# A change to a kernel

A Trainium2 kernel in raw Bass. Each change is traced through the code before it is run; then its result is given, and at the end why.

## The inputs

From the reference program:

~~~python
D_MODEL = 1024
BATCH = 1
SEQ = 256
DEPTH = 1
CHUNK = 64
EPS = 1e-6
A_HEADS = 16
A_HEAD_DIM = 64
A_WIDTH = A_HEADS * A_HEAD_DIM
LEFT_CHUNKS = 8
BAND = (LEFT_CHUNKS + 1) * CHUNK
REL_CLIP = 128
SSM_INNER = 2 * D_MODEL
SSM_HEAD_DIM = 64
SSM_HEADS = SSM_INNER // SSM_HEAD_DIM
SSM_GROUPS = 4
SSM_HPG = SSM_HEADS // SSM_GROUPS
SSM_STATE = 128
CONV_WIDTH = 4
CONV_CH = SSM_INNER + 2 * SSM_GROUPS * SSM_STATE
DT_MIN = 0.001
DT_MAX = 0.1
MEM_LEN = 256
X_HEADS = 4
X_HEAD_DIM = 256
X_WIDTH = X_HEADS * X_HEAD_DIM
N_BRANCH = 3
IN_SPLITS = (
    A_WIDTH,
    2 * A_WIDTH,
    3 * A_WIDTH,
    3 * A_WIDTH + SSM_INNER,
    3 * A_WIDTH + SSM_INNER + CONV_CH,
    3 * A_WIDTH + SSM_INNER + CONV_CH + SSM_HEADS,
    3 * A_WIDTH + SSM_INNER + CONV_CH + SSM_HEADS + X_WIDTH,
)
IN_COLS = 3 * A_WIDTH + SSM_INNER + CONV_CH + SSM_HEADS + X_WIDTH + N_BRANCH * D_MODEL
N_EXPERTS = 32
TOP_K = 4
D_EXPERT = D_MODEL
SWIGLU_LIMIT = 7.0
SWIGLU_ALPHA = 1.702
~~~

The reference program's inputs, by name, type and shape:

~~~text
x: float32 [1, 256, 1024]
mem: float32 [1, 256, 1024]
norm_mix: float32 [1, 1024]
w_in: float32 [1, 1024, 12320]
a_q_gain: float32 [1, 64]
a_k_gain: float32 [1, 64]
a_rel_bias: float32 [1, 16, 257]
conv_w: float32 [1, 4, 3072]
conv_b: float32 [1, 3072]
dt_bias: float32 [1, 32]
a_log: float32 [1, 32]
d_skip: float32 [1, 32]
ssm_norm: float32 [1, 2048]
norm_mem: float32 [1, 1024]
w_mem_kv: float32 [1, 1024, 2048]
x_q_gain: float32 [1, 256]
x_k_gain: float32 [1, 256]
w_br_a: float32 [1, 1024, 1024]
w_br_b: float32 [1, 2048, 1024]
w_br_c: float32 [1, 1024, 1024]
w_out: float32 [1, 1024, 1024]
norm_ffn: float32 [1, 1024]
w_router: float32 [1, 1024, 32]
b_router: float32 [1, 32]
w_gate: float32 [1, 32, 1024, 1024]
b_gate: float32 [1, 32, 1024]
w_up: float32 [1, 32, 1024, 1024]
b_up: float32 [1, 32, 1024]
w_down: float32 [1, 32, 1024, 1024]
b_down: float32 [1, 32, 1024]
~~~

## The kernel

This version passes the check below. Parts that the changes do not touch are left out, as marked.

~~~python
from contextlib import ExitStack
import concourse.bass as bass
from concourse import mybir
P = 128
F32 = mybir.dt.float32
F32R = mybir.dt.float32r
BF16 = mybir.dt.bfloat16
I32 = mybir.dt.int32
U32 = mybir.dt.uint32
ALU = mybir.AluOpType
ACT = mybir.ActivationFunctionType
AX = mybir.AxisListType.X
EPS = 1e-6
D = 1024
T = 256
TT = T // P
KC = D // P
NB = 512
# ... lines 19 to 29 left out
EXPERTS, TOP_K = 32, 4
BLK = 64
PASSES = T // BLK
# ... lines 33 to 47 left out
QUARTERS = 4
UNITS = QUARTERS * len(BLOCKS)
# ... lines 50 to 61 left out
GEMM = block_groups()
GEMM_AT = {g: n for n, g in enumerate(GEMM)}
HEADS = [("a", h) for h in range(A_HEADS)] + [("x", h) for h in range(X_HEADS)]
def first(name, i=0):
    return QUARTERS * BLOCK_AT[(name, i)]
def block_end(name, i):
    return first(name, 2 * i + 1 if name == "bb" else i) + QUARTERS
def schedule():
    extra = [[] for _ in range(UNITS + 2)]
    def at(w, *step):
        extra[w].append(step)
    for n, (name, i) in enumerate(BLOCKS):
        if name == "bb":
# ... lines 75 to 81 stand in the diff
        w = first("xbc", i)
        at(w + 5, "conv", 2 * i)
# ... lines 84 to 91 left out
    for part in range(5):
# ... lines 93 to 124 left out
    for c2 in range(4):
# ... lines 126 to 133 left out
    at(first("bc", 1), "mergedT", 0)
    at(first("wo", 0) + 1, "mergedT", 1)
# ... lines 136 to 145 stand in the diff
        s.append(("gemm", name, i, w % QUARTERS, w))
        if w + SPLITS - 1 < UNITS:
# ... lines 148 to 153 left out
def misc_index():
    at, n = {}, 0
    for step in SCHED:
        at[step] = n
# ... lines 158 to 164 stand in the diff
def values_end(m):
    return MISC_AT[("values", m) + HEADS[m]] + 1
def ssm_end(u):
    return MISC_AT[("ssm", u, u // TT, u % TT)] + 1 + u % TT
def hybrid_block_kernel(nc, x, mem, g_mix, w_in, w_dt, a_gains, rel_rev, conv_w, conv_b, dt_bias, a_log, d_skip,
                        g_ssm, g_mem, w_mem_kv, x_gains, w_br_a, w_br_b, w_br_c, w_out, norm_ffn, w_router,
                        b_router, w_gate, b_gate, w_up, b_up, w_down, b_down, bias_dram, out):
    with ExitStack() as ctx:
        def sb(name, shape, dt=F32):
            return ctx.enter_context(nc.sbuf_tensor(name, shape, dt))
        sems = {}
        def sem(name):
            if name not in sems:
                sems[name] = ctx.enter_context(nc.semaphore(name))
            return sems[name]
        REGION = 2048
        N_REGIONS = 14
# ... lines 182 to 189 left out
        S = placed("regions", [P, N_REGIONS + 7, REGION], F32, 0)
# ... lines 191 to 193 left out
        def by_token(i):
            return S[:, i].rearrange("p (t d) -> p t d", t=TT)
        def by_channel(i):
            return S[:, i].rearrange("p (c t) -> p c t", c=KC)
        def split_pair(hi, lo):
            return [SR[:, r].rearrange("p (c t) -> p c t", c=KC) for r in (hi, lo)]
        x_sb, xn = by_token(0), by_token(7)
# ... lines 201 to 219 left out
        qx_raw, kx_raw, vx = by_token(12), by_token(13), by_token(2)
        kxT, qxT = by_channel(3), by_channel(6)
# ... lines 222 to 229 stand in the diff
        bias_parts = placed("bias_parts", [P, 3, D], BF16, WEIGHTS_END)
        sig = sb("sig", [P, TT, NB])
        ident = sb("ident", [P, P])
        upto = sb("upto", [P, P])
        after = sb("after", [P, P])
# ... lines 235 to 244 stand in the diff
        cb_sb = sb("cb_sb", [P, CONV_T])
        head_rows = sb("head_rows", [P, 4, SSM_HEADS])
        wdt_sb = S[:, 9, 0:KC * SSM_HEADS].rearrange("p (c h) -> p c h", c=KC)
        wr_sb = sb("wr_sb", [P, KC, EXPERTS])
        craw = sb("craw", [P, 2, 2, T + TAPS])
        work = sb("work", [P, 4, NB])
        tmp = sb("tmp", [P, 2, NB])
        cbm = sb("cbm", [P, 2, 384])
        stat = sb("stat", [P, 256])
# ... lines 254 to 257 left out
        sums = stat[:, 196:200].rearrange("p (b t) -> p b t", b=2)
        ss_m, rs_m = stat[:, 200:202], stat[:, 202:204]
        ss_y = stat[:, 49:57]
# ... lines 261 to 267 stand in the diff
        idxf = stat[:, 88:104].rearrange("p (t k) -> p t k", t=TT)
        e4 = stat[:, 104:112].rearrange("p (t k) -> p t k", t=TT)
        s4 = stat[:, 112:114]
        root_in, root_out = stat[:, 128:160], stat[:, 160:192]
        idx8 = sb("idx8", [P, TT, 8], U32)
        npass_i = sb("npass_i", [1, 1], I32)
        upto_r = sb("upto_r", [P, P], F32R)
        ones_r = sb("ones_r", [P, P], F32R)
        chosen_r = sb("chosen_r", [P, TT, EXPERTS], F32R)
# ... lines 277 to 282 left out
        logits = rt[:, 0].rearrange("p (t e) -> p t e", t=TT)
        wts = rt[:, 1].rearrange("p (t e) -> p t e", t=TT)
        part = rt[:, 2].rearrange("p (t e) -> p t e", t=TT)
        chosen = chosen_r[:].bitcast(F32)
        g_sb, u_sb, sg_sb, gu_sb = (work[:, k] for k in range(4))
        act_sb, actT = tmp[:, 0], tmp[:, 1].rearrange("p (c j) -> p c j", c=4)
        yb, xgT = sig[:, 0], sig[:, 1].rearrange("p (c j) -> p c j", c=KC)
        spare = craw[:].rearrange("p a b t -> p (a b t)")
        pick = sb("pick", [P, BLK], BF16)
        hot = spare[:, 64:64 + TT * BLK].rearrange("p (t j) -> p t j", t=TT)
# ... lines 293 to 295 left out
        NPAD = PASSES * EXPERTS + 1
        place4 = tables[:, 0:TT * NPAD].rearrange("p (t i) -> p t i", t=TT)
        weight4 = tables[:, 260:260 + TT * PASSES * EXPERTS].rearrange("p (t i) -> p t i", t=TT)
        picks = tables[:, 520:520 + PASSES * EXPERTS]
        matches = work[:, 2, 0:TT * TOP_K * EXPERTS].rearrange("p (t k e) -> p t k e", t=TT, k=TOP_K)
        matched = work[:, 3, 0:TT * TOP_K * EXPERTS].rearrange("p (t k e) -> p t k e", t=TT, k=TOP_K)
        ps = ctx.enter_context(nc.psum_tensor("ps", [P, 8, NB], F32))
# ... lines 303 to 308 stand in the diff
        bias_landed = [sem(f"bias_landed{k}") for k in range(4)]
        hi_ready, lo_ready, lo_ready_pool = sem("rounded"), sem("rest_by_vector"), sem("rest_by_pool")
        unit_used = sem("quarter_used")
# ... lines 312 to 315 left out
        e_used = [sem(f"expert_used{k}") for k in range(SLOTS)]
# ... lines 317 to 322 stand in the diff
        def quarter(w):
            m = w // 2
            return halves[:, m % HALVES, 2 * (w % 2):2 * (w % 2) + 2], splits[:, w % SPLITS, 0], splits[:, w % SPLITS, 1]
# ... lines 326 to 338 left out
        def interleaved(v):
            return v.rearrange("q (p c) -> q c p", c=4)
# ... lines 341 to 346 left out
        def _(sp):
# ... lines 348 to 368 left out
            for m in range(2 * len(BLOCKS)):
# ... lines 370 to 377 left out
                if m == 2 * BLOCK_AT[("gc", 0)]:
                    sp.wait_ge(unit_used, first("mv", 1) + 4)
                    expert_load(0, 0)
                    sp.wait_ge(misc_ready, values_end(A_HEADS + X_HEADS - 1))
                    expert_load(0, 1)
                if m == 2 * BLOCK_AT[("bc", 1)]:
                    sp.wait_ge(unit_used, first("ba", 1) + 4)
                    expert_load(0, 2)
# ... lines 386 to 392 stand in the diff
                if m == 2 * BLOCK_AT[("wo", 0)]:
# ... lines 394 to 396 left out
            sp.wait_ge(lo_ready, UNITS - pool_rests(UNITS))
            sp.wait_ge(lo_ready_pool, pool_rests(UNITS))
# ... lines 399 to 411 left out
            sp.wait_ge(sem("passes_known"), 1)
# ... lines 413 to 424 left out
        def _(pool):
# ... lines 426 to 436 left out
            small = sem("small_landed")
            pool.dma_start(cw_sb[:], conv_w).then_inc(small, 16)
            pool.dma_start(cb_sb[:], conv_b).then_inc(small, 16)
            pool.dma_start(wdt_sb, w_dt.rearrange("(c p) n -> p c n", p=P)).then_inc(small, 16)
            pool.dma_start(gmem_sb[:], g_mem).then_inc(small, 16)
# ... lines 442 to 451 stand in the diff
                    w = step[1]
                    raw, hi, lo = quarter(w)
                    pool.wait_ge(hi_ready, w + 1)
                    pool.tensor_tensor(lo, raw, hi.bitcast(F32), ALU.subtract).then_inc(lo_ready_pool, 1)
                elif kind == "xdt":
# ... lines 457 to 467 left out
                    if part < 4 and part % 2 == 0:
                        ins = pool.tensor_tensor(heads(xdt[t]), heads(xs[t]), by_head(dt_sb[:, t]), ALU.mult)
                    elif part < 4:
                        pool.wait_ge(sem("xdt_ready"), 5 * half + part)
                        ins = pool.tensor_tensor(heads(xs[t]), heads(xs[t]), by_head(head_rows[:, 2]), ALU.mult)
                    else:
                        pool.wait_ge(exp_taken, 1)
                        pool.wait_ge(sem("xdt_ready"), 5 * half + 1)
                        ins = pool.tensor_tensor(heads(fx), heads(xdt[0]), by_head(decays[:, 0]), ALU.mult)
# ... lines 477 to 492 left out
        def _(act):
            roots = [0]
            def root(width):
                roots[0] += 1
                act.wait_ge(sem("variance"), roots[0])
                act.activation(root_out[:, 0:width], root_in[:, 0:width], ACT.Sqrt).then_inc(sem("root_ready"), 1)
# ... lines 499 to 512 left out
            for step in SCHED:
# ... lines 514 to 549 left out
                elif kind == "take" and step[1] == "wo":
                    i = step[2]
                    cols = slice(i * NB, (i + 1) * NB)
# ... lines 553 to 560 stand in the diff
                    name, i = step[1:]
                    cols = slice(i * NB, (i + 1) * NB)
# ... lines 563 to 660 left out
                elif kind == "ssm":
                    u, g, t = step[1:]
                    act.wait_ge(sem("gated"), u + 1)
                    if u:
# ... lines 665 to 679 stand in the diff
                with act.Fori(0, EXPERTS) as e:
                    i = b * EXPERTS + e
                    act.wait_ge(sem("g_ready"), i + 1)
                    act.activation(sg_sb, g_sb, ACT.Sigmoid, scale=ALPHA).then_inc(sem("sg_ready"), 1)
                    act.wait_ge(sem("hot_wT_ready"), i + 1)
                    act.activation(hot_wT, ps[:, D_BANK, 0:T].rearrange("p (t j) -> p t j", t=TT),
                                   ACT.Copy).then_inc(sem("scatter_ready"), 1)
# ... lines 687 to 695 stand in the diff
            def link(ins):
                chain[0] += 1
                ins.then_inc(sem("vector_chain"), 1)
                dve.wait_ge(sem("vector_chain"), chain[0])
            misc = [0]
            roots = [0]
            def group():
# ... lines 703 to 724 stand in the diff
            rstd(rs_x, ss_x, D)
# ... lines 726 to 731 left out
            for step in SCHED:
                kind = step[0]
                if kind in ("yT", "memT"):
                    pair, gain = (ybT, gssm_sb) if kind == "yT" else (memT, gmem_sb)
                    for k in range(MISC_GROUPS[kind]):
                        b = group()
                        dve.wait_ge(sem(kind + "_rounded"), 2 * (MISC_GROUPS[kind] * step[1] + k) + 2)
                        for j in range(2):
                            c = 2 * (MISC_GROUPS[kind] * step[1] + k) + j
                            ins = dve.scalar_tensor_tensor(out=pair[1][:, c], in0=ps[:, b, j * T:(j + 1) * T],
# ... lines 742 to 745 left out
                                ins.then_inc(sem("vector_chain"), 1)
                                dve.wait_ge(sem("vector_chain"), chain[0])
# ... lines 748 to 823 left out
                        dve.tensor_reduce(mx[:, t:t + 1], sc[:, lo:hi], AX, ALU.max).then_inc(sem("vector_chain"), 1)
                    dve.wait_ge(sem("vector_chain"), chain[0])
# ... lines 826 to 871 left out
                                ins.then_inc(sem("vector_chain"), 1)
                        dve.wait_ge(sem("vector_chain"), chain[0])
# ... lines 874 to 917 left out
                        .then_inc(sem("vector_chain"), 1)
                    dve.tensor_tensor(cbm[:, g % 2, P:2 * P], ps[:, b, 2 * P:3 * P], upto[:], ALU.mult)\
                        .then_inc(sem("vector_chain"), 1)
                    dve.tensor_copy(cbm[:, g % 2, 2 * P:3 * P], ps[:, b, P:2 * P]).then_inc(misc_taken, 1)
                    dve.wait_ge(sem("vector_chain"), chain[0])
# ... lines 923 to 948 left out
                elif kind == "bias":
# ... lines 950 to 953 left out
                    else:
                        dve.wait_ge(sem("bias_split"), 5 * n + turn)
                    if turn % 2 == 0:
                        ins = dve.tensor_copy(cut, raw)
                    else:
                        col = EXPERTS * (turn // 2 + 1) - 1
# ... lines 960 to 965 stand in the diff
                    for t in range(TT):
                        v = xs[t].rearrange("p (g d) -> p g d", d=GW)
                        dve.tensor_tensor(v, v, ss_y[:, t * GROUPS:(t + 1) * GROUPS].unsqueeze(2)
                                          .to_broadcast([P, GROUPS, GW]), ALU.mult).then_inc(sem("y_normed"), 1)
                elif kind == "take" and step[1] == "wo":
                    i = step[2]
# ... lines 972 to 990 stand in the diff
                    for h in range(2):
                        cols = slice(i * NB, (i + 1) * NB)
                        src = tmp[:, br % 2]
                        if (name, i) == ("bc", 1):
                            n = GEMM_AT[(name, i, h)]
                            dve.wait_ge(unit_used, block_end(name, i))
# ... lines 997 to 1008 left out
                        else:
                            link(dve.tensor_tensor(src, src, sig[:, h], ALU.mult))
# ... lines 1011 to 1073 stand in the diff
                with dve.Fori(0, EXPERTS // ROUND) as j_:
                    j = b_ * (EXPERTS // ROUND) + j_
# ... lines 1076 to 1081 stand in the diff
                            dve.tensor_scalar(hot_w[:, t], iota2[:], place4[:, t, bass.ds(i, 1)],
                                              weight4[:, t, bass.ds(i, 1)], ALU.is_equal, ALU.mult)\
                                .then_inc(sem("hot_w_ready"), 1)
                        dve.wait_ge(sem("gather_ready"), i + 1)
# ... lines 1086 to 1094 left out
                        dve.wait_ge(sem("u_ready"), i + 1)
                        dve.wait_ge(sem("gu_ready"), i + 1)
# ... lines 1097 to 1102 stand in the diff
                for h in range(2):
                    dve.wait_ge(sem("sums_ready"), 2 * t + h + 1)
                    cols = slice(h * NB, (h + 1) * NB)
# ... lines 1106 to 1108 left out
        def _(pe):
            misc = [0]
            def group():
                n = misc[0]
                misc[0] += 1
                if n >= 3:
                    pe.wait_ge(misc_taken, n - 2)
                return MISC_BANKS[n % 3]
# ... lines 1117 to 1120 left out
            def turn(dst, src):
                return pe.transpose(dst, src, ident[:])
            def by_columns(src, c2):
                b = group()
                for j in range(2):
                    for t in range(TT):
                        last = turn(ps[:, b, j * T + t * P:j * T + (t + 1) * P],
                                    src(t)[:, (2 * c2 + j) * P:(2 * c2 + j + 1) * P])
                last.then_inc(misc_ready, 1)
            def three_passes(out, lhs, rhs, start, stop):
# ... lines 1131 to 1136 stand in the diff
                kind = step[0]
# ... lines 1138 to 1142 left out
                elif kind == "gemm":
# ... lines 1144 to 1153 left out
                    if needs:
                        pe.wait_ge(misc_taken, MISC_AT[needs] + MISC_GROUPS[needs[0]])
                    if w < QUARTERS:
# ... lines 1157 to 1163 stand in the diff
                            if name == "xbc":
                                for j in range(2):
                                    cols = slice((2 * h + j) * P, (2 * h + j + 1) * P)
# ... lines 1167 to 1169 left out
                            else:
                                kk = k + KC * (i % 2) if name == "bb" else k
# ... lines 1172 to 1178 stand in the diff
                    name = step[1]
# ... lines 1180 to 1269 left out
                elif kind == "ssm":
# ... lines 1271 to 1283 left out
                    last.then_inc(misc_ready, 1)
                elif kind == "yT":
                    pe.wait_ge(sem("y_normed"), TT)
# ... lines 1287 to 1326 stand in the diff
                    for h in range(2):
                        rows = slice(64 * h, 64 * h + 64)
                        last = pe.matmul(ps[:, ACC[2 * t + h], :], hot_wT[rows, t], yb[rows], start=False, stop=False,
# ... lines 1330 to 1342 stand in the diff
                with pe.Fori(0, EXPERTS // ROUND) as j_:
# ... lines 1344 to 1350 stand in the diff
                            pe.wait_ge(e_landed[slot], (j * TURNS + turns + 1) * 16)
                            for c in range(KC // 2):
                                for h in range(2):
                                    last = pe.matmul(ps[64 * h:64 * h + 64, bank, :], xgT[:, k % 2 * 4 + c],
                                                     eslots[slot][:, c, h * NB:(h + 1) * NB],
                                                     start=(k % 2 == 0 and c == 0), stop=(k % 2 == 1 and c == 3),
# ... lines 1357 to 1362 stand in the diff
                                              start=False, stop=False, skip_group_check=True)
# ... lines 1364 to 1372 left out
                        pe.wait_ge(sem("hot_ready"), i * TT + 2 * TT)
# ... lines 1374 to 1394 left out
    src = {k: np.asarray(v) for k, v in inputs.items()}
# ... lines 1396 to 1423 left out
~~~

## The check

Each version is built for the chip and then run in the instruction-level simulator with its race detector on. The run must end, and the outputs must be finite and agree with the reference within bounds. A version can fail by a data race, a semaphore race, a deadlock, NaN or inf, wrong values, a read of memory that it has not written, or a refusal by the build. The simulator fills memory that was never written with NaN and refuses most reads of bytes that still belong to an earlier tile. The race detector takes semaphore waits and drains, with what follows from them, as order. Queue order serves between TensorE's matmuls and transposes, except in the row-tile case below; on another engine it does not order a compute instruction's write after an earlier compute instruction's read, whatever the distance. It also counts as data races, when nothing orders them, two engines on one PSUM bank and 32-partition quadrant, reads included; two matmuls from different row tiles of one tiling mode into one bank and quadrant; and two Pool instructions in which different Q7 cores both read or both write the same 16 partitions, the cores being counted from each operand's start partition. A wait on an engine's compute instruction covers its earlier compute instructions. Most reads of SBUF or PSUM bytes last written under another tensor's name are refused, padding included.

## Change 1, to the kernel above

~~~diff
--- before.py
+++ after.py
@@ -75,7 +75,8 @@
             if i % 2 == 0:
                 continue
             i = i // 2
-        at(4 * n + 4, "take", name, i)
+        if (name, i) != ("wo", 1):
+            at(4 * n + 4, "take", name, i)
         if name in ("bb", "ba", "bc"):
             at(4 * n + (4 if (name, i) == ("bc", 1) else 5), "merge", name, i)
     for i in range(6):
@@ -136,10 +137,8 @@
     for n in range(3):
         for part in range(5):
             at(first("gc", 0) + 2 + 8 * n + part, "bias", n, part)
-    for i in range(2):
-        w = first("wo", i) + QUARTERS + (1 if i == 0 else 0)
-        at(w, "outT", i)
-        at(w + 1, "logits", i)
+    at(first("wo", 1) + 1, "outT")
+    at(first("wo", 1) + 2, "logits")
     s = [("hT",)] + [("split", w) for w in range(SPLITS - 1)]
     for w in range(UNITS):
         name, i = BLOCKS[w // QUARTERS]
@@ -158,7 +157,9 @@
         n += MISC_GROUPS.get(step[0], 0)
         if step[0] == "ssm":
             n += 1 + step[3]
-    at["places"], at["end"] = n, n + 1
+    at["tail"] = n
+    at["places"] = n + TT
+    at["end"] = n + 2 * TT
     return at
 MISC_AT = misc_index()
 N_UNITS = GROUPS * TT
@@ -222,8 +223,8 @@
         ycT = split_pair(7, 12)
         merged = by_token(5)
         mergedT = split_pair(1, 6)
-        h2, h2T = by_token(12), by_channel(5)
-        gain2, bias_raw = S[:, 4, 0:D], S[:, 4, D:2 * D]
+        h2, xT = by_token(12), by_channel(5)
+        bias_raw = S[:, 4, D:2 * D]
         eslots = [S[:, a:a + 2].rearrange("p a (c n) -> p (a c) n", n=D) for a in (10, 2, 8, 13, 15, 17, 19, 6)]
         bias4 = placed("bias4", [P, 4, T], F32, WEIGHTS_END)
         wdt_r = placed("wdt_r", [P, 2, KC, SSM_HEADS], F32R, WEIGHTS_END + 4 * T)
@@ -235,10 +236,13 @@
         ones = S[:, 13, 0:P]
         iota_i = sb("iota_i", [P, BLK], I32)
         iota_j = sb("iota_j", [P, BLK])
+        iota1 = sb("iota1", [P, BLK])
         iota2 = sb("iota2", [P, 2, BLK])
         steps_b = sb("steps_b", [P, PASSES])
         gmem_sb = sb("gmem_sb", [P, KC])
         gssm_sb = sb("gssm_sb", [P, INNER // P])
+        gain2_sb = sb("gain2_sb", [P, KC])
+        gain2_rows = sb("gain2_rows", [P, KC])
         ag_sb = sb("ag_sb", [P, 2])
         xg_sb = sb("xg_sb", [P, 4])
         cw_sb = sb("cw_sb", [P, CONV_T, TAPS])
@@ -261,7 +265,6 @@
         ss_2 = stat[:, 57:59]
         ss_part = stat[:, 204:208]
         rs_2 = stat[:, 59:61]
-        rs_for_act = stat[:, 208:210]
         npass_f, cmax = stat[:, 61:62], stat[:, 62:63]
         over = stat[:, 64:68]
         mx8 = stat[:, 72:88].rearrange("p (t k) -> p t k", t=TT)
@@ -303,6 +306,7 @@
         GEMM_BANKS, EXP_BANK, MISC_BANKS = (0, 1, 2, 3), 7, (4, 5, 6)
         ACC, G_BANK, U_BANK, X_BANK, D_BANK = (0, 1, 2, 3), 4, 5, 6, 7
         gemm_taken = sem("gemm_taken")
+        gain2_landed = sem("gain2_landed")
         misc_ready, misc_taken = sem("misc_ready"), sem("misc_taken")
         exp_ready, exp_taken = sem("exp_ready"), sem("exp_taken")
         landed = [sem(f"half_landed{k}") for k in range(HALVES)]
@@ -317,6 +321,7 @@
         def place(r, k):
             return (r * LOADS + k) % SLOTS, (r * LOADS + k) // SLOTS
         MISC_END = MISC_AT["end"]
+        COUNT_BANK = EXP_BANK
         GEMM_END = len(GEMM)
         def pool_rests(n):
             return n // QUARTERS
@@ -386,7 +391,6 @@
                 if m == 2 * BLOCK_AT[("wo", 1)]:
                     sp.wait_ge(unit_used, first("gc", 1) + 4)
                     sp.dma_start(x_sb, x.rearrange("a (t p) d -> p (a t) d", p=P)).then_inc(sem("x_again"), 16)
-                    sp.dma_start(gain2, norm_ffn.partition_broadcast(P)).then_inc(sem("gain2_landed"), 16)
                 if m == 2 * BLOCK_AT[("gc", 1)]:
                     sp.wait_ge(unit_used, first("ba", 1) + 4)
                     bias_load(0)
@@ -442,10 +446,13 @@
             pool.dma_start(gssm_sb[:], g_ssm).then_inc(small, 16)
             pool.dma_start(ag_sb[:], a_gains).then_inc(small, 16)
             pool.dma_start(xg_sb[:], x_gains).then_inc(small, 16)
-            pool.dma_start(wr_sb[:].rearrange("p (h c) n -> p h c n", h=2),
-                           w_router.rearrange("(h p c) n -> p h c n", h=2, p=P)).then_inc(small, 16)
+            pool.dma_start(wr_sb[:], w_router.rearrange("(c p) n -> p c n", p=P)).then_inc(small, 16)
             for j, row in enumerate((dt_bias, a_log, d_skip, b_router)):
                 pool.dma_start(head_rows[:, j], row.partition_broadcast(P)).then_inc(small, 16)
+            pool.dma_start(gain2_sb[:], norm_ffn.rearrange("(c p) -> p c", p=P),
+                           allow_slow_non_contiguous=True).then_inc(gain2_landed, 16)
+            pool.dma_start(gain2_rows[:].rearrange("p (h c) -> p h c", h=2),
+                           norm_ffn.rearrange("(h p c) -> p h c", h=2, p=P)).then_inc(gain2_landed, 16)
             for step in SCHED:
                 kind = step[0]
                 if kind == "split" and step[1] % QUARTERS == QUARTERS - 1:
@@ -553,8 +560,6 @@
                     for h in range(2):
                         act.wait_ge(gemm_taken, GEMM_AT[("wo", i, h)] + 1)
                         act.wait_ge(sem("br_merged"), 12)
-                        if i:
-                            act.wait_ge(sem("out_squares"), h + 1)
                         act.activation(tmp[:, h], x_sb[:, h, cols], ACT.Square, accum_out=ss_part[:, 2 * i + h:2 * i + h + 1])\
                             .then_inc(sem("out_squares"), 1)
                 elif kind == "take" and step[1:] != ("bc", 1):
@@ -665,15 +670,19 @@
                         act.wait_ge(sem("y_squares"), u)
                     act.activation(sq_junk, xs[t][:, g * GW:(g + 1) * GW], ACT.Square,
                                    accum_out=ss_y[:, t * GROUPS + g:t * GROUPS + g + 1]).then_inc(sem("y_squares"), 1)
-            root(TT)
-            act.wait_ge(sem("second_norm"), 1)
-            act.wait_ge(misc_ready, MISC_AT["places"])
             for t in range(TT):
-                act.activation(h2[:, t], h2[:, t], ACT.Copy, scale=rs_for_act[:, t:t + 1]).then_inc(sem("h2_ready"), 1)
+                act.wait_ge(gemm_taken, GEMM_AT[("wo", 1, t)] + 1)
+                act.wait_ge(sem("out_squares"), TT + t)
+                act.activation(tmp[:, t], x_sb[:, t, NB:2 * NB], ACT.Square, accum_out=ss_part[:, TT + t:TT + t + 1])\
+                    .then_inc(sem("out_squares"), 1)
+                root(1)
+                act.wait_ge(sem("second_norm"), t + 1)
+                for h in range(2):
+                    cols = slice(h * NB, (h + 1) * NB)
+                    act.activation(h2[:, t, cols].rearrange("q (c p) -> q c p", c=4), interleaved(x_sb[:, t, cols]),
+                                   ACT.Copy, scale=rs_2[:, t:t + 1]).then_inc(sem("h2_ready"), 1)
             act.wait_ge(sem("top_shifted"), 1)
             act.activation(e4, e4, ACT.Exp).then_inc(sem("top_exp"), 1)
-            act.wait_ge(sem("gather_ready"), 1)
-            act.activation(xgT.rearrange("p c j -> p (c j)"), ps[:, X_BANK, :], ACT.Copy).then_inc(sem("xg_ready"), 1)
             act.wait_ge(sem("passes_known"), 1)
             n_pass = act.value_load(npass_i[0:1, 0:1], min_val=1, max_val=PASSES)
             with act.Fori(0, n_pass) as b:
@@ -687,9 +696,6 @@
                     act.wait_ge(sem("actT_out"), i + 1)
                     act.activation(actT.rearrange("p c j -> p (c j)"), ps[:, G_BANK, :], ACT.Copy)\
                         .then_inc(sem("actT_ready"), 1)
-                    act.wait_ge(sem("gather_ready"), i + 2)
-                    act.activation(xgT.rearrange("p c j -> p (c j)"), ps[:, X_BANK, :], ACT.Copy)\
-                        .then_inc(sem("xg_ready"), 1)
         @block.vector
         def _(dve):
             chain = [0]
@@ -703,22 +709,28 @@
                 misc[0] += 1
                 dve.wait_ge(misc_ready, misc[0])
                 return MISC_BANKS[(misc[0] - 1) % 3]
-            def rstd(dst, src, width):
+            def variance(dst, src, width):
                 roots[0] += 1
+                dve.tensor_scalar(root_in[:, 0:dst.shape[1]], src, 1.0 / width, EPS, ALU.mult, ALU.add)\
+                    .then_inc(sem("variance"), 1)
+            def inverse_root(dst):
                 n = dst.shape[1]
                 v, r = root_in[:, 0:n], root_out[:, 0:n]
-                dve.tensor_scalar(v, src, 1.0 / width, EPS, ALU.mult, ALU.add).then_inc(sem("variance"), 1)
                 dve.wait_ge(sem("root_ready"), roots[0])
                 link(dve.reciprocal(dst, r))
                 link(dve.tensor_tensor(r, dst, v, ALU.mult))
                 link(dve.tensor_tensor(r, r, dst, ALU.mult))
                 link(dve.tensor_scalar(r, r, -0.5, 1.5, ALU.mult, ALU.add))
-                link(dve.tensor_tensor(dst, dst, r, ALU.mult))
+                return dve.tensor_tensor(dst, dst, r, ALU.mult)
+            def rstd(dst, src, width):
+                variance(dst, src, width)
+                link(inverse_root(dst))
             dve.wait_ge(sem("masks"), 3)
             dve.tensor_copy(upto_r[:], upto[:]).then_inc(sem("vector_side"), 1)
             dve.tensor_copy(ones_r[:], ones).then_inc(sem("vector_side"), 1)
             dve.wait_ge(sem("iota"), 1)
             link(dve.tensor_copy(iota_j[:], iota_i[:]))
+            dve.tensor_scalar(iota1[:], iota_j[:], 1.0, None, ALU.add).then_inc(sem("vector_side"), 1)
             dve.tensor_copy(iota2[:], iota_j[:].unsqueeze(1).to_broadcast([P, 2, BLK])).then_inc(sem("vector_side"), 1)
             dve.tensor_scalar(steps_b[:], iota_j[:, 0:PASSES], float(BLK), None, ALU.mult).then_inc(sem("vector_side"), 1)
             dve.wait_ge(sem("row_squares"), 2)
@@ -960,6 +972,12 @@
                         ins = dve.scalar_tensor_tensor(out=raw, in0=cut, scalar=after[0:96, col:col + 1], in1=raw,
                                                        op0=ALU.mult, op1=ALU.subtract)
                     ins.then_inc(sem("bias_split"), 1)
+                    if (n, turn) == (2, 1):
+                        for p in range(PASSES):
+                            for r in range(3):
+                                rows = slice(EXPERTS * r, EXPERTS * (r + 1))
+                                dve.tensor_copy(picks[rows, p * EXPERTS:(p + 1) * EXPERTS], ident[rows, rows])\
+                                    .then_inc(sem("picks_ready"), 1)
                 elif kind == "ynorm":
                     dve.wait_ge(sem("y_squares"), N_UNITS)
                     rstd(ss_y, ss_y, GW)
@@ -972,19 +990,17 @@
                     cols = slice(i * NB, (i + 1) * NB)
                     dve.wait_ge(unit_used, block_end("wo", i))
                     dve.wait_ge(sem("x_again"), 16)
-                    dve.wait_ge(sem("gain2_landed"), 16)
                     for h in range(2):
                         n = GEMM_AT[("wo", i, h)]
                         dve.tensor_tensor(x_sb[:, h, cols], x_sb[:, h, cols], ps[:, GEMM_BANKS[n % 4], :], ALU.add)\
                             .then_inc(gemm_taken, 1)
-                        dve.wait_ge(gemm_taken, n + 1)
-                        dve.tensor_tensor(h2[:, h, cols].rearrange("q (c p) -> q c p", c=4),
-                                          interleaved(x_sb[:, h, cols]), interleaved(gain2[:, cols]), ALU.mult)\
-                            .then_inc(sem("out_scaled"), 1)
+                    dve.wait_ge(gain2_landed, 32)
+                    dve.tensor_tensor(wr_sb[:], wr_sb[:], gain2_sb[:].unsqueeze(2).to_broadcast([P, KC, EXPERTS]),
+                                      ALU.mult).then_inc(sem("router_scaled"), 1)
                 elif kind == "outT":
-                    for c2 in range(2 * step[1], 2 * step[1] + 2):
+                    for c2 in range(2):
                         b = group()
-                        dve.tensor_copy(h2T[:, 2 * c2:2 * c2 + 2], ps[:, b, :].rearrange("p (c t) -> p c t", c=2))\
+                        dve.tensor_copy(xT[:, 2 * c2:2 * c2 + 2], ps[:, b, :].rearrange("p (c t) -> p c t", c=2))\
                             .then_inc(misc_taken, 1)
                 elif kind == "merge":
                     name, i = step[1:]
@@ -1011,63 +1027,92 @@
                             dve.tensor_tensor(merged[:, h, cols], merged[:, h, cols], src, ALU.add)\
                                 .then_inc(sem("br_merged"), 1)
                         br += 1
-            dve.wait_ge(sem("out_squares"), 2 * TT)
-            link(dve.tensor_tensor(ss_2, ss_part[:, 0:2], ss_part[:, 2:4], ALU.add))
-            rstd(rs_2, ss_2, D)
-            dve.tensor_copy(rs_for_act, rs_2).then_inc(sem("second_norm"), 1)
-            dve.wait_ge(exp_ready, 2 + 2 * N_UNITS)
-            for t in range(TT):
+            across = [P, TOP_K, EXPERTS]
+            def add_out(t):
+                n = GEMM_AT[("wo", 1, t)]
+                if t == 0:
+                    dve.wait_ge(sem("wo_first_tile"), 1)
+                else:
+                    dve.wait_ge(unit_used, UNITS)
+                dve.tensor_tensor(x_sb[:, t, NB:2 * NB], x_sb[:, t, NB:2 * NB], ps[:, GEMM_BANKS[n % 4], :], ALU.add)\
+                    .then_inc(gemm_taken, 1)
+            def take_xT(t):
+                b = group()
+                dve.tensor_copy(xT[:, 4:8, t * P:(t + 1) * P], ps[:, b, :].rearrange("p (c t) -> p c t", c=4))\
+                    .then_inc(misc_taken, 1)
+            def norm_begin(t):
+                dve.wait_ge(sem("out_squares"), TT + t + 1)
+                link(dve.tensor_tensor(ss_2[:, t:t + 1], ss_part[:, t:t + 1], ss_part[:, TT + t:TT + t + 1], ALU.add))
+                variance(rs_2[:, t:t + 1], ss_2[:, t:t + 1], D)
+            def choose(t):
+                inverse_root(rs_2[:, t:t + 1]).then_inc(sem("second_norm"), 1)
+                dve.wait_ge(sem("second_norm"), t + 1)
+                dve.wait_ge(sem("logits_ready"), t + 1)
                 dve.scalar_tensor_tensor(out=logits[:, t], in0=ps[:, EXP_BANK, t * EXPERTS:(t + 1) * EXPERTS],
                                          scalar=rs_2[:, t:t + 1], in1=head_rows[:, 3], op0=ALU.mult, op1=ALU.add)\
-                    .then_inc(exp_taken, 1)
-            dve.wait_ge(exp_taken, 1 + 2 * N_UNITS + TT)
-            for t in range(TT):
-                chain[0] += 1
-                dve.max(mx8[:, t], logits[:, t]).then_inc(sem("vector_chain"), 1)
-            dve.wait_ge(sem("vector_chain"), chain[0])
+                    .then_inc(sem("logits_taken"), 1)
+                dve.wait_ge(sem("logits_taken"), t + 1)
+                link(dve.max(mx8[:, t], logits[:, t]))
+                link(dve.max_index(idx8[:, t], mx8[:, t], logits[:, t]))
+                link(dve.tensor_copy(idxf[:, t], idx8[:, t]))
+                link(dve.tensor_tensor(matches[:, t], iota_j[:, 0:EXPERTS].unsqueeze(1).to_broadcast(across),
+                                       idxf[:, t, 0:TOP_K].unsqueeze(2).to_broadcast(across), ALU.is_equal))
+                with nc.allow_low_precision(reason="sums of zeros and ones"):
+                    dve.tensor_reduce(chosen_r[:, t], matches[:, t].rearrange("p k e -> p e k"), AX, ALU.add)\
+                        .then_inc(sem("chosen_ready"), 1)
+            def find_first(t):
+                b = group()
+                dve.wait_ge(sem("chosen_ready"), t + 1)
+                dve.tensor_tensor(part[:, t], ps[:, b, 0:EXPERTS], chosen[:, t], ALU.mult).then_inc(misc_taken, 1)
+                dve.wait_ge(misc_taken, misc[0])
+                dve.tensor_scalar(hot[:, t], iota1[:], part[:, t, 0:1], None, ALU.is_equal)\
+                    .then_inc(sem("hot_ready"), 1)
+            def find(i):
+                for t in range(TT):
+                    dve.tensor_scalar(hot[:, t], iota_j[:], place4[:, t, bass.ds(i, 1)], None, ALU.is_equal)\
+                        .then_inc(sem("hot_ready"), 1)
+            def take_gathered(n):
+                dve.wait_ge(sem("gather_ready"), n)
+                dve.tensor_tensor(xgT, ps[:, X_BANK, :].rearrange("p (c j) -> p c j", c=KC),
+                                  gain2_rows[:].unsqueeze(2).to_broadcast([P, KC, BLK]), ALU.mult)\
+                    .then_inc(sem("xg_ready"), 1)
+            add_out(0)
+            take_xT(0)
+            norm_begin(0)
+            choose(0)
+            add_out(1)
+            take_xT(1)
+            norm_begin(1)
+            find_first(0)
+            choose(1)
             dve.tensor_tensor(e4, mx8[:, :, 0:TOP_K], mx8[:, :, 0:1].to_broadcast([P, TT, TOP_K]), ALU.subtract)\
                 .then_inc(sem("top_shifted"), 1)
-            for t in range(TT):
-                chain[0] += 1
-                dve.max_index(idx8[:, t], mx8[:, t], logits[:, t]).then_inc(sem("vector_chain"), 1)
-            dve.wait_ge(sem("vector_chain"), chain[0])
-            link(dve.tensor_copy(idxf, idx8[:]))
-            across = [P, TT, TOP_K, EXPERTS]
-            link(dve.tensor_tensor(matches, iota_j[:, 0:EXPERTS].unsqueeze(1).unsqueeze(1).to_broadcast(across),
-                                   idxf[:, :, 0:TOP_K].unsqueeze(3).to_broadcast(across), ALU.is_equal))
-            link(dve.tensor_reduce(part, matches.rearrange("p t k e -> p t e k"), AX, ALU.add))
-            dve.tensor_copy(chosen_r[:], part).then_inc(sem("chosen_ready"), 1)
+            find_first(1)
+            dve.wait_ge(sem("counts_ready"), 1)
+            dve.tensor_reduce(cmax, ps[:, COUNT_BANK, 0:EXPERTS], AX, ALU.max).then_inc(sem("counts_taken"), 1)
+            dve.wait_ge(sem("counts_taken"), 1)
+            link(dve.tensor_scalar(over, steps_b[:], cmax, None, ALU.is_lt))
+            link(dve.tensor_reduce(npass_f, over, AX, ALU.add))
+            dve.tensor_copy(npass_i[:], npass_f[0:1, :]).then_inc(sem("passes_known"), 1)
+            take_gathered(1)
+            dve.memset(yb, 0.0).then_inc(sem("yb_ready"), 1)
             dve.wait_ge(sem("top_exp"), 1)
             link(dve.tensor_reduce(s4, e4, AX, ALU.add))
             link(dve.reciprocal(s4, s4))
             link(dve.tensor_tensor(e4, e4, s4.unsqueeze(2).to_broadcast([P, TT, TOP_K]), ALU.mult))
-            link(dve.tensor_tensor(matched, matches, e4.unsqueeze(3).to_broadcast(across), ALU.mult))
+            for t in range(TT):
+                chain[0] += 1
+                dve.tensor_tensor(matched[:, t], matches[:, t], e4[:, t].unsqueeze(2).to_broadcast(across), ALU.mult)\
+                    .then_inc(sem("vector_chain"), 1)
+            dve.wait_ge(sem("vector_chain"), chain[0])
             link(dve.tensor_reduce(wts, matched.rearrange("p t k e -> p t e k"), AX, ALU.add))
-            def find(i):
-                for t in range(TT):
-                    dve.tensor_scalar(hot[:, t], iota_j[:], place4[:, t, bass.ds(i, 1)], None, ALU.is_equal)\
-                        .then_inc(sem("hot_ready"), 1)
-            b = group()
-            dve.wait_ge(sem("chosen_ready"), 1)
-            link(dve.tensor_tensor(part, ps[:, b, 0:64].rearrange("p (t e) -> p t e", t=TT), chosen, ALU.mult))
-            dve.tensor_reduce(cmax, ps[:, b, 64:64 + EXPERTS], AX, ALU.max).then_inc(misc_taken, 1)
+            chain[0] += 1 + 2 * PASSES
+            dve.memset(place4[:, :, PASSES * EXPERTS:NPAD], -1.0).then_inc(sem("vector_chain"), 1)
             for p in range(PASSES):
                 cols = slice(p * EXPERTS, (p + 1) * EXPERTS)
-                link(dve.tensor_scalar(place4[:, :, cols], part, -1.0 - BLK * p, None, ALU.add))
-                if p == 0:
-                    find(0)
-            dve.wait_ge(misc_taken, misc[0])
-            link(dve.tensor_scalar(over, steps_b[:], cmax, None, ALU.is_lt))
-            link(dve.tensor_reduce(npass_f, over, AX, ALU.add))
-            dve.tensor_copy(npass_i[:], npass_f[0:1, :]).then_inc(sem("passes_known"), 1)
-            dve.memset(yb, 0.0).then_inc(sem("yb_ready"), 1)
-            link(dve.memset(place4[:, :, PASSES * EXPERTS:NPAD], -1.0))
-            for p in range(PASSES):
-                cols = slice(p * EXPERTS, (p + 1) * EXPERTS)
-                link(dve.tensor_copy(weight4[:, :, cols], wts))
-                for r in range(3):
-                    rows = slice(EXPERTS * r, EXPERTS * (r + 1))
-                    link(dve.tensor_copy(picks[rows, cols], ident[rows, rows]))
+                dve.tensor_scalar(place4[:, :, cols], part, -1.0 - BLK * p, None, ALU.add).then_inc(sem("vector_chain"), 1)
+                dve.tensor_copy(weight4[:, :, cols], wts).then_inc(sem("vector_chain"), 1)
+            dve.wait_ge(sem("vector_chain"), chain[0])
             dve.wait_ge(sem("passes_known"), 1)
             n_pass = dve.value_load(npass_i[0:1, 0:1], min_val=1, max_val=PASSES)
             with dve.Fori(0, n_pass) as b_:
@@ -1076,6 +1121,8 @@
                     for r in range(ROUND):
                         i = j * ROUND + r
                         (slot_g, turn_g), (slot_u, turn_u), (slot_d, turn_d) = place(r, 1), place(r, 3), place(r, 5)
+                        if r == 0:
+                            dve.wait_ge(sem("picks_ready"), 3 * PASSES)
                         dve.tensor_copy(pick[0:96], picks[0:96, bass.ds(i, 1)].to_broadcast([96, BLK]))\
                             .then_inc(sem("pick_ready"), 1)
                         for t in range(TT):
@@ -1097,6 +1144,7 @@
                         dve.scalar_tensor_tensor(out=act_sb.rearrange("q (c p) -> q c p", c=4),
                                                  in0=interleaved(u_sb), scalar=1.0, in1=interleaved(gu_sb),
                                                  op0=ALU.add, op1=ALU.mult).then_inc(sem("act_ready"), 1)
+                        take_gathered(i + 2)
                         dve.wait_ge(e_used[slot_d], j * TURNS + turn_d + 1)
                         dve.tensor_copy(yb, ps[:, D_BANK, :]).then_inc(sem("yb_ready"), 1)
             for t in range(TT):
@@ -1131,6 +1179,11 @@
                 pe.matmul(out, lhs[0], rhs[0], start=start, stop=False, skip_group_check=True)
                 pe.matmul(out, lhs[1], rhs[0], start=False, stop=False, skip_group_check=True)
                 return pe.matmul(out, lhs[0], rhs[1], start=False, stop=stop, skip_group_check=True)
+            def router(t, half):
+                for c in range(4 * half, 4 * half + 4):
+                    last = pe.matmul(ps[:, EXP_BANK, t * EXPERTS:(t + 1) * EXPERTS], xT[:, c, t * P:(t + 1) * P],
+                                     wr_sb[:, c], start=(c == 0 and t == 0), stop=(c == KC - 1), skip_group_check=True)
+                return last
             pe.wait_ge(sem("masks"), 3)
             n = 0
             for step in SCHED:
@@ -1157,7 +1210,8 @@
                         pe.wait_ge(misc_taken, MISC_AT[("hT",)] + q + 1)
                     if opens and n >= 4:
                         pe.wait_ge(gemm_taken, n - 2)
-                    for h in range(2):
+                    last_block = (name, i) == ("wo", 1)
+                    for h in range(1 if last_block else 2):
                         b = GEMM_BANKS[(n + h) % 4]
                         for c in range(2):
                             k = 2 * q + c
@@ -1172,7 +1226,10 @@
                                 tok = slice(h * P, (h + 1) * P)
                                 last = three_passes(ps[:, b, :], (lhs[0][:, kk, tok], lhs[1][:, kk, tok]),
                                                     (hi[:, c], lo[:, c]), opens and c == 0, closes and c == 1)
-                    last.then_inc(unit_used, 1)
+                    if not last_block:
+                        last.then_inc(unit_used, 1)
+                    elif closes:
+                        last.then_inc(sem("wo_first_tile"), 1)
                     if closes:
                         n += 2
                 elif kind == "headT":
@@ -1287,40 +1344,74 @@
                     for c2 in range(2 * step[1], 2 * step[1] + 2):
                         by_columns(lambda t: xs[t], c2)
                 elif kind == "outT":
-                    pe.wait_ge(sem("out_scaled"), 2 * step[1] + 2)
-                    for c2 in range(2 * step[1], 2 * step[1] + 2):
-                        by_columns(lambda t: h2[:, t], c2)
+                    pe.wait_ge(gemm_taken, GEMM_AT[("wo", 0, 1)] + 1)
+                    for c2 in range(2):
+                        by_columns(lambda t: x_sb[:, t], c2)
                 elif kind == "logits":
-                    pe.wait_ge(misc_taken, MISC_AT[("outT", step[1])] + 2)
+                    pe.wait_ge(misc_taken, MISC_AT[("outT",)] + 2)
+                    pe.wait_ge(sem("router_scaled"), 1)
                     pe.wait_ge(exp_taken, 1 + 2 * N_UNITS)
                     for t in range(TT):
-                        for c in range(4 * step[1], 4 * step[1] + 4):
-                            last = pe.matmul(ps[:, EXP_BANK, t * EXPERTS:(t + 1) * EXPERTS],
-                                             h2T[:, c, t * P:(t + 1) * P], wr_sb[:, c], start=(c == 0 and t == 0),
-                                             stop=(c == KC - 1), skip_group_check=True)
-                    if step[1] == 1:
-                        last.then_inc(exp_ready, 1)
+                        router(t, 0)
                 elif kind == "mergedT":
                     pe.wait_ge(sem("br_merged"), 10 + 2 * step[1])
                     for c2 in range(2 * step[1], 2 * step[1] + 2):
                         by_columns(lambda t: merged[:, t], c2)
+            def second_tile(q):
+                w = first("wo", 1) + q
+                hi, lo = quarter(w)[1:]
+                b = GEMM_BANKS[GEMM_AT[("wo", 1, 1)] % 4]
+                for c in range(2):
+                    k = 2 * q + c
+                    last = three_passes(ps[:, b, :], (mergedT[0][:, k, P:T], mergedT[1][:, k, P:T]),
+                                        (hi[:, c], lo[:, c]), k == 0, k == KC - 1)
+                last.then_inc(unit_used, 1)
+            def turn_out(t):
+                b = group()
+                pe.wait_ge(gemm_taken, GEMM_AT[("wo", 1, t)] + 1)
+                for c in range(4):
+                    last = turn(ps[:, b, c * P:(c + 1) * P], x_sb[:, t, (4 + c) * P:(5 + c) * P])
+                last.then_inc(misc_ready, 1)
+            def last_logits(t):
+                pe.wait_ge(misc_taken, MISC_AT["tail"] + t + 1)
+                router(t, 1).then_inc(sem("logits_ready"), 1)
+            def gather(t0=0, t1=TT):
+                for t in range(t0, t1):
+                    for c in range(KC):
+                        last = pe.matmul(ps[:, X_BANK, c * BLK:(c + 1) * BLK], h2[:, t, c * P:(c + 1) * P], hot[:, t],
+                                         start=(t == 0 and c == 0), stop=(t == TT - 1), skip_group_check=True)
+                if t1 == TT:
+                    last.then_inc(sem("gather_ready"), 1)
+            second_tile(0)
+            turn_out(0)
+            second_tile(1)
+            last_logits(0)
+            second_tile(2)
+            second_tile(3)
+            turn_out(1)
+            b = group()
             pe.wait_ge(sem("chosen_ready"), 1)
+            pe.matmul(ps[:, b, 0:EXPERTS], upto_r[:], chosen_r[:, 0], start=True, stop=True).then_inc(misc_ready, 1)
+            last_logits(1)
             b = group()
-            pe.matmul(ps[:, b, 0:EXPERTS], upto_r[:], chosen_r[:, 0], start=True, stop=True)
-            pe.matmul(ps[:, b, EXPERTS:2 * EXPERTS], upto_r[:], chosen_r[:, 1], start=True, stop=False)
-            pe.matmul(ps[:, b, EXPERTS:2 * EXPERTS], ones_r[:], chosen_r[:, 0], start=False, stop=True)
-            for t in range(TT):
-                last = pe.matmul(ps[:, b, 64:64 + EXPERTS], ones_r[:], chosen_r[:, t], start=(t == 0), stop=(t == 1))
-            last.then_inc(misc_ready, 1)
+            pe.matmul(ps[:, b, 0:EXPERTS], ones_r[:], chosen_r[:, 0], start=True, stop=False, skip_group_check=True)
             pe.wait_ge(gemm_taken, GEMM_END)
             for bank in ACC:
                 pe.matmul(ps[:, bank, 0:1], ident[:], after[:, P - 1:P], start=True, stop=False, skip_group_check=True)
-            def gather():
-                for c in range(KC):
-                    for t in range(TT):
-                        last = pe.matmul(ps[:, X_BANK, c * BLK:(c + 1) * BLK], h2[:, t, c * P:(c + 1) * P], hot[:, t],
-                                         start=(t == 0), stop=(t == TT - 1))
-                last.then_inc(sem("gather_ready"), 1)
+            pe.wait_ge(sem("hot_ready"), 1)
+            pe.wait_ge(sem("h2_ready"), 2)
+            pe.wait_ge(misc_taken, MISC_AT["places"] + 1)
+            gather(0, 1)
+            pe.wait_ge(sem("chosen_ready"), 2)
+            pe.matmul(ps[:, b, 0:EXPERTS], upto_r[:], chosen_r[:, 1], start=False, stop=True, skip_group_check=True)\
+                .then_inc(misc_ready, 1)
+            pe.wait_ge(sem("logits_taken"), TT)
+            for t in range(TT):
+                last = pe.matmul(ps[:, COUNT_BANK, 0:EXPERTS], ones_r[:], chosen_r[:, t], start=(t == 0), stop=(t == 1))
+            last.then_inc(sem("counts_ready"), 1)
+            pe.wait_ge(sem("hot_ready"), 2)
+            pe.wait_ge(sem("h2_ready"), 4)
+            gather(1, 2)
             def scatter(n, signal=None):
                 pe.wait_ge(sem("yb_ready"), n + 1)
                 for t in range(TT):
@@ -1330,13 +1421,11 @@
                                          skip_group_check=True)
                         if signal is not None:
                             last.then_inc(signal, 1)
-            pe.wait_ge(sem("hot_ready"), TT)
             pe.wait_ge(sem("hot_wT_zero"), 1)
-            pe.wait_ge(sem("h2_ready"), TT)
             pe.wait_ge(misc_taken, MISC_END)
-            gather()
+            pe.wait_ge(sem("counts_taken"), 1)
             pe.wait_ge(sem("bias_split"), 15)
-            pe.wait_ge(exp_taken, 1 + 2 * N_UNITS + TT)
+            pe.wait_ge(sem("logits_taken"), TT)
             pe.wait_ge(sem("passes_known"), 1)
             n_pass = pe.value_load(npass_i[0:1, 0:1], min_val=1, max_val=PASSES)
             with pe.Fori(0, n_pass) as b_:
@@ -1344,7 +1433,6 @@
                     j = b_ * (EXPERTS // ROUND) + j_
                     for r in range(ROUND):
                         i = j * ROUND + r
-                        pe.wait_ge(sem("pick_ready"), i + 1)
                         pe.wait_ge(sem("xg_ready"), i + 1)
                         for k in range(4):
                             bank, (slot, turns) = (G_BANK, U_BANK)[k // 2], place(r, k)
@@ -1357,6 +1445,7 @@
                                                      skip_group_check=True)
                             last.then_inc(e_used[slot], 1)
                             if k % 2 == 0:
+                                pe.wait_ge(sem("pick_ready"), i + 1)
                                 for h in range(2):
                                     pe.matmul(ps[64 * h:64 * h + 64, bank, :], pick[0:96],
                                               bias_parts[0:96, k // 2, h * NB:(h + 1) * NB],
~~~

### Trace

1. Hunks in order.
- Schedule: `("take","wo",1)` is dropped; one `outT` and one `logits` remain; `tail`=n, `places`=n+2, `end`=n+4.
- Buffers: `xT` in region 5; new `iota1`, `gain2_sb`, `gain2_rows`; `rs_for_act` and `gain2` go; `COUNT_BANK`=7.
- DMA: `wr_sb` in `(c p)` order; two Pool loads on `gain2_landed`.
- ACT: square, `root(1)` and `h2` per tile; the `xgT` copies leave.
- DVE: `rstd` is split; `picks` is written in bias step (2,1); `wr_sb` is scaled; per-tile tail; `take_gathered` reads bank 6.
- PE: `router`; block `wo,1` is split by tile; `gather` runs with t outermost; the `pick_ready` wait moves.

2. Layouts. `by_columns` and `turn_out` transpose `x_sb` in natural order, so `xT[p,c]` is channel 128c+p. `wr_sb` and `gain2_sb` both use `(c p)`. `h2` chunk 4h+c, column p, is channel 512h+4p+c, and `gain2_rows` is `(h p c) -> p h c`, indexed 4h+c like `xgT`. Is the router scaled twice? Only `take wo 0` survives, so once, behind `gain2_landed` 32, the full count of both DMAs. PE waits `router_scaled` 1. DVE's wait on `small_landed` for `wr_sb` is left out; the number of DMAs on it is unchanged.

3. Last block. The four quarters run with h=0 only, and `wo_first_tile` fires at the close. `second_tile(0..3)` rereads each split and raises `unit_used` to UNITS-3..UNITS, each after that quarter's last read. All four splits must be live together. `SPLITS` and the split's wait are left out, so a deadlock there cannot be shown. Bank (n+1)%4 is freed by `gemm_taken` n-2 at the opening.

4. Tail order; T0 = `tail`, G = `GEMM_AT[("wo",1,0)]`.
- `add_out(0)`: `gemm_taken` G+1. `turn_out(0)`: `misc_ready` T0+1. `take_xT(0)`: `misc_taken` T0+1, which releases `last_logits(0)`.
- ACT waits G+1 and `out_squares` 2, gives 3. `norm_begin(0)` waits 3. `choose(0)` gives `chosen_ready` 1.
- `add_out(1)` waits UNITS, gives G+2. `turn_out(1)`: T0+2. Prefix matmul: T0+3. `take_xT(1)` releases `last_logits(1)`.
- ACT waits G+2 and 3, gives 4. `find_first(0)`: `misc_taken` T0+3 = `places`+1, `hot_ready` 1.
- `gather(0,1)` needs these and `h2_ready` 2, which follows `second_norm` 1.
- `choose(1)`, then `misc_ready` T0+4, `find_first(1)`: `misc_taken` T0+4 = `MISC_END`, `hot_ready` 2. `h2_ready` ends at 4.
No printed wait needs a later instruction of its own queue.

5. Root scratch. Can `variance(1)` overwrite `root_in[:,0:1]` too early? ACT's read is covered by the `root_ready` wait, DVE's by links, and `second_norm` 1 is waited on DVE itself. ACT's second write of `root_out` follows `variance`, which covers the earlier DVE reads. DVE and ACT each advance `roots` twice. ACT reads `rs_2[:,t]` behind `second_norm` t+1, while DVE writes only the other column.

6. Bank 7. `router(0,0)` has the only `start`; t=1 finds clear bits and overwrites, as the Trainium skill's page "PSUM — Partial Sum Buffer" states for disjoint columns. Does `router(1,1)` collide with the read in `choose(0)`? It waits `misc_taken` T0+2 from `take_xT(1)`, a later DVE instruction, which covers that read. The count matmuls wait `logits_taken` 2, the `cmax` reduce waits `counts_ready`, and the loop waits `counts_taken` before using `D_BANK`.

7. Bank 6. `gather(0,1)` starts at t=0, c=0; c=1..7 overwrite columns 64..511; t=1 accumulates. Earlier readers are groups up to T0+2, covered by `misc_taken` `places`+1. Group T0+3 is open across `gather(0,1)` in bank `MISC_BANKS[T0 % 3]`. If T0 % 3 were 2, that bank would be 6 and columns 0..31 would be overwritten, giving wrong places. `MISC_GROUPS` and most of the schedule are left out, so T0 cannot be formed.

8. Removed waits. ACT's `misc_ready` wait guarded PE's transposes of `h2`, which no longer exist. Region 12 earlier held `ycT`, read by PE before `wo`; ACT's wait on G+1 descends from `wo_first_tile`. ACT writes both halves of `h2[:,t]` under `S` before `gather` reads them. `xT[:,0:4]` and `xT[:,4:8]` overwrite `merged` behind `misc_ready` from PE instructions later than the `mergedT` transposes. `tmp[:,t]` is rewritten behind `out_squares` 2 and 3. The last `exp_ready` increment goes together with its wait.

9. DVE tail arithmetic. `iota1 == part[:,t,0]` equals `iota_j == part-1`; unchosen tokens hold 0 and `iota1` starts at 1. `part` is read behind `misc_taken` `misc[0]`. `chain += 1+2*4` = 9 matches one memset and eight writes to disjoint columns; `wts` is linked before them. `matched` adds 2 for 2 increments. `tensor_reduce` writes `chosen_r` as float32r inside `allow_low_precision`, which addresses the builder's low-precision check; the Trainium skill does not say more. Each new DVE instruction has at most one PSUM input.

10. `picks`. Twelve disjoint copies start at partitions 0, 32 and 64; the wait is 3·4 = 12, the final count. `tables` is defined in lines left out, so its tenant at bias step (2,1) is not known. `iota1` adds one `vector_side` increment; no wait on it is printed.

11. Expert loop, i = 0, 15 and last. `xg_ready` i+1 now comes from DVE.
- Bank 6: the gather of trip i follows PE's `xg_ready` i+1 wait, which covers the prior read.
- `xgT`: `take_gathered(i+2)` waits `gather_ready` i+2, and the printed `hot_ready` wait of that gather stands after trip i's gate and up matmuls.
- Banks 4 and 5: DVE's reads precede `act_ready`, hence `take_gathered(i+2)`.
- ACT's `actT` read of bank 4 was also covered by the old `xg_ready`. PE's down matmuls consume `actT` in the same trip, since DVE waits `e_used[slot_d]` there; their `actT_ready` wait is left out.
- `pick_ready` i+1 is waited at k=0, ahead of the first read of `pick`.
- The last trip waits 32·n_pass+1 gathers, the count that ACT's removed wait used.
In trip 0 PE may start while DVE still builds `matched`; until `pick_ready` it writes only bank 4, behind `MISC_END`.

12. Weighing. No printed line yields a fault. Open items depend on unseen lines: T0 % 3 (wrong values), `SPLITS` below 4 (deadlock), the tenant of `tables` (race), the float32r reduce (refusal). The riskiest new access that can be traced is `router(1,1)` into bank 7 beside the read in `choose(0)`, closed by `pe.wait_ge(misc_taken, MISC_AT["tail"] + t + 1)`. The version is expected to pass.

Verdict before the run: it passes the check (chance of passing: 68 in 100).

### Result

The version passed the check. It also gave the right result on a Trainium2 chip.

## Why change 1 passed

A near version failed with a data race:

~~~text
PsumBankConflict: PSUM bank conflict (core 0): DVE READ(ps) and the earlier PE WRITE(ps) both use PSUM bank 4, partitions 0-31, and nothing orders them: the earlier instruction is PE instruction #2639 and engine DVE is only synchronized with PE instructions through #2638.
Prior Instruction I-6494 :  PE Matmult out=[dt.float32@ps_set+2112:[[4096, 128], [1, 32]]] in=[dt.float32r@chosen_r_set+32:[[64, 128], [1, 32]], dt.float32r@ones_r_set:[[128, 128], [1, 128]]] start_tensor_calc=False stop_tensor_calc=True tile_size=(128, 128) tile_position=(0, 0)  update:S[counts_ready]++1
[cut]
~~~

From that version to this one:

~~~diff
--- before.py
+++ after.py
@@ -322,4 +322,5 @@
             return (r * LOADS + k) % SLOTS, (r * LOADS + k) // SLOTS
         MISC_END = MISC_AT["end"]
+        COUNT_BANK = EXP_BANK
         GEMM_END = len(GEMM)
         def pool_rests(n):
@@ -1089,6 +1090,5 @@
             find_first(1)
             dve.wait_ge(sem("counts_ready"), 1)
-            b = MISC_BANKS[(misc[0] - 1) % 3]
-            dve.tensor_reduce(cmax, ps[:, b, 64:64 + EXPERTS], AX, ALU.max).then_inc(sem("counts_taken"), 1)
+            dve.tensor_reduce(cmax, ps[:, COUNT_BANK, 0:EXPERTS], AX, ALU.max).then_inc(sem("counts_taken"), 1)
             dve.wait_ge(sem("counts_taken"), 1)
             link(dve.tensor_scalar(over, steps_b[:], cmax, None, ALU.is_lt))
@@ -1396,5 +1396,4 @@
             b = group()
             pe.matmul(ps[:, b, 0:EXPERTS], ones_r[:], chosen_r[:, 0], start=True, stop=False, skip_group_check=True)
-            pe.matmul(ps[:, b, 64:64 + EXPERTS], ones_r[:], chosen_r[:, 0], start=False, stop=False, skip_group_check=True)
             pe.wait_ge(gemm_taken, GEMM_END)
             for bank in ACC:
@@ -1407,6 +1406,8 @@
             pe.matmul(ps[:, b, 0:EXPERTS], upto_r[:], chosen_r[:, 1], start=False, stop=True, skip_group_check=True)\
                 .then_inc(misc_ready, 1)
-            pe.matmul(ps[:, b, 64:64 + EXPERTS], ones_r[:], chosen_r[:, 1], start=False, stop=True, skip_group_check=True)\
-                .then_inc(sem("counts_ready"), 1)
+            pe.wait_ge(sem("logits_taken"), TT)
+            for t in range(TT):
+                last = pe.matmul(ps[:, COUNT_BANK, 0:EXPERTS], ones_r[:], chosen_r[:, t], start=(t == 0), stop=(t == 1))
+            last.then_inc(sem("counts_ready"), 1)
             pe.wait_ge(sem("hot_ready"), 2)
             pe.wait_ge(sem("h2_ready"), 4)
~~~

The tightest place is the second places group in the tail. PE closes it with `upto_r[:], chosen_r[:, 1]` into `ps[:, b, 0:EXPERTS]` and raises `misc_ready`, and `find_first(1)` then reads that bank on DVE. No later PE write may touch the bank while that read runs.

In the near version the count matmul into `ps[:, b, 64:64 + EXPERTS]` came one instruction after the `misc_ready` matmul. The message names it: offset 2112 = 4·512 + 64, bank 4, `update:S[counts_ready]++1`, instruction #2639, with DVE synchronized only through #2638. The reader's line is cut from the message, but the code leaves only one: `find_first(1)` holds the only DVE read of `ps` between the wait on that `misc_ready` and the `counts_ready` wait, and it reads columns 0..31. The message reports the conflict by bank and partitions, and the rule is in the Trainium skill, page "PSUM — Partial Sum Buffer": two engines on one bank and quadrant collide even on disjoint columns.

This version sets `COUNT_BANK = EXP_BANK`, so the counts go to bank 7. `pe.wait_ge(sem("logits_taken"), TT)` puts them after both logits reads of bank 7. The `cmax` reduce waits `counts_ready`, and PE waits `counts_taken` before the loop uses bank 7 as `D_BANK`.

The trace in hindsight. Step 6 decided it: the counts land in bank 7 behind `logits_taken` 2, with `counts_ready` and `counts_taken` around the read. The trace never asked whether PE writes the last places bank after raising `misc_ready`, which is where the near version broke; in this code no such write comes before the wait on `MISC_END`. Steps 2, 3, 7, 9, 10 and 11 rested on left-out lines or unknown builder behaviour. The message puts the bank open across `gather(0, 1)` at 4 in the near version, so T0 % 3 is 0; the printed difference moves no `group()` call. The pass settles the split count, the tenant of `tables` and the float32r reduce.

To carry over. When a PSUM result is handed over by a semaphore, check that no later matmul writes the same bank and quadrant, even at other columns, before the reader has signalled. When such a matmul moves to another bank, find the wait that covers that bank's last reader.
